# A change to a kernel

A Trainium2 kernel in raw Bass. Each change is traced through the code before it is run; then its result is given, and at the end why.

## The inputs

From the reference program:

~~~python
D_MODEL = 1024
BATCH = 1
SEQ = 256
DEPTH = 2
HEAD_DIM = 64
N_HEADS_A = 4
N_HEADS_B = 6
N_HEADS_C = 6
WIDTH_A = N_HEADS_A * HEAD_DIM
WIDTH_B = N_HEADS_B * HEAD_DIM
WIDTH_C = N_HEADS_C * HEAD_DIM
MIX_WIDTH = WIDTH_A + WIDTH_B + WIDTH_C
DIFF_DIM = HEAD_DIM // 2
ROPE_THETA = 500000.0
ROPE_FRACTION = 4
Q_BLOCK = 128
DILATED_CONFIGS = ((128, 1), (512, 4), (2048, 16))
SW_BLOCK = 64
GRID_W = 64
NA_ROWS_MAX = 8
NA_COLS = 16
D_FF_DENSE = 2816
N_EXPERTS = 8
TOP_K = 2
D_FF_EXPERT = 3584
N_DENSE = (DEPTH + 1) // 2
N_MOE = DEPTH // 2
DEEPNORM_ALPHA = (2 * DEPTH) ** 0.25
DEEPNORM_BETA = (8 * DEPTH) ** -0.25
LN_EPS = 1e-5
NEG = -1e30
kernel_name = 'hybrid_diff_dilated_natten_moe_encoder'
_drawn_inputs = setup_inputs
def setup_inputs(seed: int = 0) -> dict:
    key = jax.random.key(seed)
    ks = jax.random.split(key, 18)
    D = D_MODEL
    f32 = jnp.float32
    def nrm(k, shape, scale):
        return jax.random.normal(k, shape, f32) * scale
    col_scale = np.ones(3 * MIX_WIDTH, np.float32)
    off = 0
    for w in (WIDTH_A, WIDTH_B, WIDTH_C):
        col_scale[off + 2 * w: off + 3 * w] = DEEPNORM_BETA
        off += 3 * w
    return {
        'x': nrm(ks[0], (BATCH, SEQ, D), 1.0),
        'w_in': nrm(ks[1], (DEPTH, D, 3 * MIX_WIDTH), D ** -0.5) * jnp.asarray(col_scale),
        'w_out': nrm(ks[2], (DEPTH, MIX_WIDTH, D), MIX_WIDTH ** -0.5 * DEEPNORM_BETA),
        'beta_mix': 1.0 + nrm(ks[3], (DEPTH, MIX_WIDTH), 0.02),
        'diff_lambda': nrm(ks[4], (DEPTH, 4, DIFF_DIM), 0.1),
        'diff_norm_g': 1.0 + nrm(ks[5], (DEPTH, HEAD_DIM), 0.02),
        'na_rpb': nrm(ks[6], (DEPTH, N_HEADS_C, 2 * NA_ROWS_MAX - 1, 2 * NA_COLS - 1), 0.02),
        'ln1_g': 1.0 + nrm(ks[7], (DEPTH, D), 0.02),
        'ln1_b': nrm(ks[8], (DEPTH, D), 0.02),
        'ln2_g': 1.0 + nrm(ks[9], (DEPTH, D), 0.02),
        'ln2_b': nrm(ks[10], (DEPTH, D), 0.02),
        'ffn_w_gate': nrm(ks[11], (N_DENSE, D, D_FF_DENSE), D ** -0.5),
        'ffn_w_up': nrm(ks[12], (N_DENSE, D, D_FF_DENSE), D ** -0.5),
        'ffn_w_down': nrm(ks[13], (N_DENSE, D_FF_DENSE, D), D_FF_DENSE ** -0.5 * DEEPNORM_BETA),
        'moe_w_router': nrm(ks[14], (N_MOE, D, N_EXPERTS), D ** -0.5),
        'moe_w_gate': nrm(ks[15], (N_MOE, N_EXPERTS, D, D_FF_EXPERT), D ** -0.5),
        'moe_w_up': nrm(ks[16], (N_MOE, N_EXPERTS, D, D_FF_EXPERT), D ** -0.5),
        'moe_w_down': nrm(ks[17], (N_MOE, N_EXPERTS, D_FF_EXPERT, D), D_FF_EXPERT ** -0.5 * DEEPNORM_BETA),
    }
def setup_inputs(seed=0):
    import zlib
    import numpy as np
    out = dict(_drawn_inputs(seed))
    spreads = {}
    factors = {'beta_mix': 7.239, 'diff_lambda': 3.895, 'diff_norm_g': 8.0, 'na_rpb': 64.0}
    for name, (base, spread) in spreads.items():
        noise = np.random.default_rng([zlib.crc32(name.encode()), seed]).standard_normal(out[name].shape)
        drawn = base * np.exp(spread * noise) if base else spread * noise
        out[name] = __import__('jax').numpy.asarray(drawn.astype(out[name].dtype))
    for name, factor in factors.items():
        out[name] = (out[name] * factor).astype(out[name].dtype)
    return out
~~~

## The kernel

This version passes the check below. Parts that the changes do not touch are left out, as marked.

~~~python
from contextlib import ExitStack
import math
import numpy as np
import concourse.bass as bass
from concourse import mybir
P = 128
D = 1024
SEQ = 256
NT = SEQ // P
KT = D // P
DEPTH = 2
HD = 64
HA, HB, HC = 4, 6, 6
WA, WB, WC = HA * HD, HB * HD, HC * HD
# ... lines 15 to 18 left out
F_DENSE, F_EXP, NE = 2816, 3584, 8
# ... lines 20 to 23 left out
SMALL = P // 4
MAX_LARGE = min(NE, TOP * SEQ // (SMALL + 1))
CW = 512
# ... lines 27 to 31 left out
AX = mybir.AxisListType
QA, KA, VA = 0, WA, 2 * WA
QB, KB, VB = 3 * WA, 3 * WA + WB, 3 * WA + 2 * WB
QC, KC, VC = 3 * (WA + WB), 3 * (WA + WB) + WC, 3 * (WA + WB) + 2 * WC
# ... lines 36 to 41 left out
NH = 3
# ... lines 43 to 46 left out
U_OUT = D // 256
FFN_W = [CW] * (F_DENSE // CW) + [F_DENSE % CW]
U_FFN_COL = [2] * (F_DENSE // CW) + [1]
U_FFN = 2 * sum(U_FFN_COL) + F_DENSE // 256
BASE_IN = [0, U_IN + U_OUT + U_FFN]
BASE_OUT = [b + U_IN for b in BASE_IN]
BASE_FFN = BASE_OUT[0] + U_OUT
BASE_MOE = BASE_OUT[1] + U_OUT
WIDE = 2 * CW
NCH = 1 + (F_EXP - CW) // WIDE
PARTS = [2] + [4] * (NCH - 1)
HALVES_OF = [1] + [2] * (NCH - 1)
# ... lines 59 to 63 left out
GATHER_AT = 4
# ... lines 65 to 89 left out
TRIO, PAIR, REST = interleaved(2, 3), interleaved(1, 1), interleaved(0, 1)
U_TRIO, U_PAIR, U_REST = len(TRIO), len(PAIR), len(REST)
DUMMY = NE
AT_KEY, AT_LARGE, AT_TRIO, AT_PAIR, AT_REST = 24, 48, 49, 50, 51
# ... lines 94 to 158 left out
def encoder(nc, x, w_in, w_out, beta_mix, diff_lambda, diff_norm_g, na_rpb, ln1_g, ln1_b, ln2_g, ln2_b,
            ffn_w_gate, ffn_w_up, ffn_w_down, moe_w_router, moe_w_gate, moe_w_up, moe_w_down, table, out):
    ctx = ExitStack()
    with ctx:
        def sb(name, shape, dt=F32, scope=None):
            return (scope or ctx).enter_context(nc.sbuf_tensor(name, shape, dt))
        def sem(name):
            return ctx.enter_context(nc.semaphore(name))
        raw = sb("raw", [P, NR, UNIT])
# ... lines 168 to 175 stand in the diff
        tab = sb("tab", [P, TABLE_W])
        gain_a = sb("gain_a", [P, DEPTH, HD])
        router_parts = sb("router_parts", [P, KT, 2 * NE], F32R)
# ... lines 179 to 187 left out
        with ExitStack() as s:
            proj = sb("proj", [P, NT, QKV], scope=s)
            qk_hi = sb("qk_hi", [P, 2 * KT, SEQ], F32R, scope=s)
# ... lines 191 to 212 left out
        with ExitStack() as s:
            raw_last = sb("raw_last", [P, UNIT], scope=s)
            hT_hi = sb("hT_hi", [P, F_EXP // P, SEQ], F32R, scope=s)
            hT_lo = sb("hT_lo", [P, F_EXP // P, SEQ], F32R, scope=s)
            hid_last = sb("hid_last", [P, WIDE], scope=s)
# ... lines 218 to 232 left out
            first = sb("first", [P, NT, NE], scope=s)
# ... lines 234 to 236 left out
            gate = sb("gate", [P, 3, NT], scope=s)
# ... lines 238 to 243 left out
            order = sb("order", [P, NE], scope=s)
            place = sb("place", [P, NE], scope=s)
            counts = sb("counts", [P, 2], scope=s)
# ... lines 247 to 252 stand in the diff
            o, w = TABLE[name]
            v = tab[:, o:o + w]
            if len(shape) == 2:
                v = v.rearrange("p (a b) -> p a b", b=shape[1])
            return v
        ident = const("ident")
# ... lines 259 to 264 left out
        hi_done = sem("hi_done")
        lo_done = sem("lo_done")
        unit_used = sem("unit_used")
# ... lines 268 to 303 left out
        rstd_ready = sem("rstd_ready")
        ln_done = sem("ln_done")
        ln_half = sem("ln_half")
# ... lines 307 to 312 stand in the diff
        e_silu = sem("e_silu")
        e_hid = sem("e_hid")
        e_psum = sem("e_psum")
# ... lines 316 to 349 left out
        added = sem("added")
# ... lines 351 to 366 left out
        def gathers_behind(units):
            first = {-1 if units is REST else 0: 0}
# ... lines 369 to 383 left out
        def hidden_part(c, tt, h):
            at = TILE_AT[c] + 4 * h
            return (slice(None), slice(at, at + 4), slice(tt * P, (tt + 1) * P))
        def additions(units):
            adds = []
            for u, (who, i, kind, c, part) in enumerate(units):
# ... lines 390 to 392 left out
                    adds += [(spot + 1, 0, "S", i, q) for spot, quarters in scatter_units(units, i) for q in quarters]
            return [(u, who, i, q) for u, _, who, i, q in sorted(adds, key=lambda a: a[0:2])]
        def added_at(units, who, i, q):
# ... lines 396 to 401 stand in the diff
            pairs = [(h, h) for h in range(HA)] if kind == "a" else [(h, h + 1) for h in range(0, HB, 2)]
            GROUPS += [(seg, kind, qt, pair) for pair in pairs]
        NG = len(GROUPS)
        SEG_END = [max(i for i, g in enumerate(GROUPS) if g[0] == seg) + 1 for seg in range(len(SEGMENTS))]
# ... lines 406 to 420 left out
        QK_BANK = [2, 3, 0, 1, 2, 6, 7, 6]
        TOKEN_BANKS = (4, 5, 0, 1)
        MERGED_IN = {(10, 1): 0, (11, 1): 1}
# ... lines 424 to 429 stand in the diff
                return [(j, k) for j in range(4)]
            base, r = (4, k - 2) if k < 5 else (10, k - 5)
            if r < 2:
# ... lines 433 to 461 left out
        def _(sp):
            def load_tokens(tt):
                sp.dma_start(xtok[:, tt, :], x[0, tt * P:(tt + 1) * P, :]).then_inc(x_in[tt], 16)
            def load(n, src):
                if n >= NR:
                    sp.wait_ge(lo_done, n - NR + 1)
                fill(raw[:, n % NR, :], src, raw_in[n % NR], n == BASE_IN[0])
            def fill(to, src, landed, first):
                k = src.shape[1]
                to = to.rearrange("p (k n) -> p k n", k=k)
                if first:
                    sp.dma_start(to[:, 0:k // 2, :], src[:, 0:k // 2, :]).then_inc(first_in, 16)
                    sp.dma_start(to[:, k // 2:, :], src[:, k // 2:, :]).then_inc(landed, 16)
                else:
                    sp.dma_start(to, src).then_inc(landed, 16)
# ... lines 477 to 482 left out
            for l in range(DEPTH):
# ... lines 484 to 491 left out
                if l == 0:
                    cols = ffn_units(U_FFN_COL)
# ... lines 494 to 645 left out
        def _(act):
            act.dma_start(tab[:, 0:P], table[:, 0:P]).then_inc(ident_in, 16)
            def split_hi(n):
                act.wait_ge(raw_in[n % NR], 16 * (n // NR + 1))
                if n >= NH:
                    act.wait_ge(unit_used, n - NH + 1)
                nc.scalar.activation(w_hi[:, n % NH, :], raw[:, n % NR, :], ACT.Copy).then_inc(hi_done, 1)
            HALVES = (slice(0, UNIT // 2), slice(UNIT // 2, UNIT))
            def first_split_hi(n):
                act.wait_ge(first_in, 16)
                nc.scalar.activation(w_hi[:, n % NH, HALVES[0]], raw[:, n % NR, HALVES[0]], ACT.Copy).then_inc(first_hi, 1)
                act.wait_ge(raw_in[0], 16)
                nc.scalar.activation(w_hi[:, n % NH, HALVES[1]], raw[:, n % NR, HALVES[1]], ACT.Copy).then_inc(hi_done, 1)
            def static_split(n):
                if n < BASE_MOE:
                    split_hi(n)
            def transposed(rnd, tt):
                for half in range(2):
                    g = 2 * tt + half
                    act.wait_ge(t_psum, 4 * rnd + g + 1)
                    nc.scalar.activation(xT_hi[:, 4 * half:4 * half + 4, tt * P:(tt + 1) * P],
                                         bank[:, TOKEN_BANKS[g], :].rearrange("p (k t) -> p k t", t=P), ACT.Copy).then_inc(t_hi, 1)
            def qk_group(l, k):
                act.wait_ge(qk_psum, 8 * l + k + 1)
                nc.scalar.activation(qk_part(qk_hi, k), qk_psum_part(k), ACT.Copy).then_inc(qk_hi_in, 1)
            def merged_group(l, m):
                act.wait_ge(m_psum, N_MERGED * l + m + 1)
                nc.scalar.activation(merged_part(qk_hi, m), merged_psum_part(m), ACT.Copy).then_inc(m_hi, 1)
            def proj_copy(l, u, tt):
# ... lines 675 to 677 left out
                else:
                    act.wait_ge(unit_used, BASE_IN[l] + u + 1)
                nc.scalar.activation(proj[:, tt, j * CW:(j + 1) * CW], bank[:, 6 + tt, :],
                                     ACT.Copy).then_inc(proj_in, 1)
            def exps(l, a):
# ... lines 683 to 687 left out
                for i in range(2):
                    at = sum_column(kind, heads, i)
                    src = bank[:, 2 * (ga % 2) + i, 0:SEQ] if kind == "a" else score[:, ga % 2, i, :]
# ... lines 691 to 695 left out
            def prob_copy(l, a):
# ... lines 697 to 701 left out
                nc.scalar.activation(probT[:, ga % 2, 0:n, :], bank[:, 4, 0:n * P].rearrange("p (n q) -> p n q", q=P),
                                     ACT.Copy).then_inc(p_in, 1)
            def next_operand(rnd, n):
# ... lines 705 to 735 stand in the diff
                    transposed(0, 0)
                    act.dma_start(tab[:, P:], table[:, P:]).then_inc(consts_in, 16)
                    first_split_hi(0)
# ... lines 739 to 764 left out
                static_split(BASE_OUT[l] + 2)
# ... lines 766 to 774 left out
                static_split(BASE_OUT[l] + NH)
                merged_group(l, 3)
                prob_copy(l, 19)
                static_split(BASE_OUT[l] + 1 + NH)
                merged_group(l, 4)
# ... lines 780 to 786 stand in the diff
            act.wait_ge(led, 1)
            leader = act.value_load(lead[0:1, 0:1], min_val=0, max_val=NE - 1)
            act.wait_ge(pieces_in, 16 * NE)
            act.wait_ge(unit_used, BASE_MOE - NH + 1)
            nc.scalar.activation(w_hi[:, BASE_MOE % NH, HALVES[0]], first_piece(act.snap(leader * PIECE)), ACT.Copy).then_inc(first_hi, 1)
            act.wait_ge(diff_ready, 1)
            nc.scalar.activation(e_diff[:], top[:, 1, :], ACT.Exp).then_inc(diff_exped, 1)
            nc.scalar.activation(lam_exp[:], lam_exp[:], ACT.Silu)
# ... lines 795 to 798 left out
            def large_split(at, load, o, off, use):
                j, m = load[at[o]], BASE_MOE + o
                if o == 0 and at is LARGE_AT["trio"]:
                    act.wait_ge(block_in[0], 16)
                    nc.scalar.activation(w_hi[:, m % NH, HALVES[1]], block_buffer(0)[:, HALVES[1]], ACT.Copy).then_inc(hi_done, 1)
                    return
                act.wait_ge(block_in[j % NRE], 16 * (j // NRE + 1) + use)
                if o >= NH:
                    act.wait_ge(unit_used, BASE_MOE + at[o - NH] + 1 + off)
                elif at is LARGE_AT["trio"]:
                    act.wait_ge(unit_used, m - NH + 1)
                else:
                    act.wait_ge(unit_used, BASE_MOE + off)
                nc.scalar.activation(w_hi[:, m % NH, :], block_buffer(j), ACT.Copy).then_inc(hi_done, 1)
            def gathered_rows(item):
                act.wait_ge(rows_psum, item + 1)
                nc.scalar.activation(xg[:], bank[:, 5, 0:D // 4], ACT.Copy).then_inc(rows_in, 1)
            def gathered(item):
                act.wait_ge(gather_psum, item + 1)
                nc.scalar.activation(xs[:].rearrange("p (g a) j -> p a g j", a=2),
                                     bank[:, 5, D // 4:D // 2].rearrange("p (a g j) -> p a g j", a=2, j=SMALL),
                                     ACT.Copy).then_inc(g_in, 1)
            def small_half(c, kind, cs, used):
                act.wait_ge(unit_used, used)
# ... lines 823 to 826 left out
                nc.scalar.activation(hid_s[P // 2:P, c % 2, :], bank[P // 2:P, 6 if kind == "gate" else 7, :],
                                     ACT.Copy).then_inc(s_half, 1)
            def small_gate(c, cs):
                act.wait_ge(s_gate, cs + (c + 1))
                h = hid_s[0:SMALL * HALVES_OF[c], c % 2, :]
                nc.scalar.activation(h, h, ACT.Silu).then_inc(s_silu, 1)
            def small_hidden(c, cs):
                act.wait_ge(s_psum, cs + (c + 1))
                n = HALVES_OF[c]
                nc.scalar.activation(hs[:, TILE_AT[c]:TILE_AT[c] + 4 * n, :].rearrange("p (h k) j -> p k h j", h=n),
                                     bank[:, 5, 0:4 * n * SMALL].rearrange("p (k h j) -> p k h j", h=n, j=SMALL),
                                     ACT.Copy).then_inc(s_in, 1)
            def large_gate(c, tt, gb, eb, used):
                if tt == 0:
                    act.wait_ge(half_done, gb + (2 * c + 1))
                else:
                    act.wait_ge(unit_used, used)
# ... lines 844 to 846 left out
                nc.scalar.activation(hid_of[tt][:, 0:n * CW].rearrange("p (h n) -> p h n", h=n),
                                     bank[:, 2 * tt:2 * tt + n, :], ACT.Silu).then_inc(e_silu, 1)
            def large_hidden_hi(c, tt, h, eb):
                act.wait_ge(e_psum, eb + (group_number(c, tt, h) + 1))
                nc.scalar.activation(hT_hi[hidden_part(c, tt, h)],
                                     bank[:, 4, :].rearrange("p (k t) -> p k t", t=P), ACT.Copy).then_inc(e_hi, 1)
# ... lines 853 to 855 left out
            def run_units(units, at, load, off, use, large, small):
# ... lines 857 to 863 left out
                for u, (who, i, kind, c, part) in enumerate(units):
                    n = BASE_MOE + u
                    before = units[u - 1] if u else None
                    group = hidden_group(kind, c, part) if who == "L" else None
# ... lines 868 to 911 left out
        def _(dve):
# ... lines 913 to 929 left out
            def static_split(n):
                if n < BASE_MOE:
                    split_lo(n)
# ... lines 933 to 1009 left out
            def heads_out(l, seg):
                kind, qt = SEGMENTS[seg]
                c0, w, b0 = {"a": (QA, WA, 0), "b": (QB, WB, WA), "c": (QC, WC, WA + WB)}[kind]
                at = qt * WA if kind == "a" else 0
                return qt, c0, w, b0, bank[:, 5, at:at + w].rearrange("p (h d) -> p h d", d=HD)
            def squares(l, seg):
                qt, c0, w, b0, o = heads_out(l, seg)
# ... lines 1017 to 1022 left out
            def merge_a(l, seg):
                qt, c0, w, b0, o = heads_out(l, seg)
# ... lines 1025 to 1031 left out
                nc.vector.tensor_tensor(m, oa[:], rms_a[:].unsqueeze(2).broadcast_to([P, HA, HD]),
                                        ALU.mult).then_inc(merged, 1)
            def merge(l, seg):
                qt, c0, w, b0, o = heads_out(l, seg)
# ... lines 1036 to 1040 left out
                nc.vector.tensor_tensor(m, o, r.unsqueeze(2).broadcast_to([P, n, HD]), ALU.mult).then_inc(o_read, 1)
                dve.wait_ge(o_read, l * NSEG + seg + 1)
                mf = proj[:, qt, c0:c0 + w]
                nc.vector.tensor_tensor(mf, mf, row[:, b0:b0 + w], ALU.mult).then_inc(merged, 1)
            def norm_sums(ln, tt, v, banks=None, unit=0, between=None):
                for h in range(2):
                    vh = v[:, h * CW:(h + 1) * CW]
                    if banks:
# ... lines 1049 to 1051 left out
                        else:
                            dve.wait_ge(unit_used, unit + 1)
# ... lines 1054 to 1060 left out
                nc.vector.tensor_scalar(var_eps[:, tt:tt + 1], mean_var[:, tt, 1:2], EPS, None,
                                        ALU.add).then_inc(var_ready, 1)
            def normalise(ln, tt, v, gains):
# ... lines 1064 to 1068 left out
                nc.vector.scalar_tensor_tensor(v, v, rstd[:, tt:tt + 1], gains[:, 1, :],
                                               ALU.mult, ALU.add).then_inc(ln_done, 1)
            def normalise_halves(ln, tt, v, gains, between=None):
# ... lines 1072 to 1074 left out
                for h in halves:
                    link(nc.vector.scalar_tensor_tensor(v[:, h], v[:, h], mean_var[:, tt, 0:1], gains[:, 0, h],
                                                        ALU.subtract, ALU.mult))
                dve.wait_ge(rstd_ready, ln * NT + tt + 1)
                for h, ready in zip(halves, (ln_half, ln_done)):
                    nc.vector.scalar_tensor_tensor(v[:, h], v[:, h], rstd[:, tt:tt + 1], gains[:, 1, h],
                                                   ALU.mult, ALU.add).then_inc(ready, 1)
                if between:
                    between()
            def norm_and_operand(ln, banks, n, rnd):
# ... lines 1085 to 1087 left out
                norm_sums(ln, 1, xtok[:, 1, :], banks, n, None if router_next else lambda: transposed(rnd, 0))
                normalise_halves(ln, 1, xtok[:, 1, :], acc, (lambda: transposed(rnd, 0)) if router_next else None)
                transposed(rnd, 1)
# ... lines 1091 to 1122 stand in the diff
                    transposed(0, 0)
                    first_split_lo(0)
                    split_lo(1)
                    transposed(0, 1)
                    split_lo(2)
                for u in range(U_IN):
                    for tt in range(NT):
                        if (u, tt) == (1, 1):
# ... lines 1131 to 1133 left out
                            static_split(BASE_IN[l] + NH)
# ... lines 1135 to 1164 left out
                static_split(BASE_OUT[l] + 2)
# ... lines 1166 to 1172 left out
                static_split(BASE_OUT[l] + NH)
                merge(l, 5)
                static_split(BASE_OUT[l] + 1 + NH)
# ... lines 1176 to 1182 stand in the diff
            for tt in range(NT):
                for ch in range(2):
                    c = slice(ch * CW, (ch + 1) * CW)
                    nc.vector.tensor_scalar(acc[:, tt, c], xtok[:, tt, c], ALPHA, None,
                                            ALU.mult).then_inc(added, ADDED_0 // 4)
# ... lines 1188 to 1192 left out
            nc.vector.tensor_scalar(place[:], e8, -float(2 * NE), None, ALU.add)
            dve.wait_ge(logit_psum, 1)
            link(nc.vector.tensor_reduce(logit[:], bank[:, 6, 0:NT * 2 * NE].rearrange("p (t b e) -> p t e b", b=2, e=NE),
                                         AX.X, ALU.add))
# ... lines 1197 to 1214 left out
            nc.vector.tensor_scalar(lead[:], counts[:, 0:1], float(2 * NE), None, ALU.add).then_inc(led, 1)
# ... lines 1216 to 1243 left out
            nc.vector.tensor_tensor(top[:, 1, :], top[:, 1, :], top[:, 0, :], ALU.subtract).then_inc(diff_ready, 1)
            leader = dve.value_load(lead[0:1, 0:1], min_val=0, max_val=NE - 1)
            dve.wait_ge(first_hi, 2)
            nc.vector.tensor_tensor(w_lo[:, BASE_MOE % NH, HALVES[0]], first_piece(dve.snap(leader * PIECE)),
                                    w_hi[:, BASE_MOE % NH, HALVES[0]].bitcast(F32), ALU.subtract).then_inc(first_lo, 1)
# ... lines 1249 to 1340 left out
            def run_units(units, at, load, off, off_l, large, small, done):
# ... lines 1342 to 1346 left out
                def add_outputs(u):
                    which = {}
                    for k, (v, who, i, q) in enumerate(adds):
                        if v != u:
                            continue
                        if (who, i) not in which:
                            row = dve.snap(n_large + (small + i) + AT_KEY) if who == "S" else fix(large + i)
                            which[who, i] = dve.value_load(work[0:1, bass.ds(row, 1)], min_val=0,
                                                           max_val=DUMMY if who == "S" else NE - 1)
                        same = [a[3] for a in adds[0:k]]
# ... lines 1357 to 1361 left out
                for u, (who, i, kind, c, part) in enumerate(units):
                    used = off + (BASE_MOE + u + 1)
                    group = hidden_group(kind, c, part) if who == "L" else None
# ... lines 1365 to 1424 left out
        def _(pe):
# ... lines 1426 to 1438 left out
            def operand(rnd, src, ready, after=0):
                def transposed(tt):
                    transpose_tile(rnd, tt, lambda kt: src(tt, kt), lambda half: ready(tt, half))
                def high_ready(tt, half):
                    pe.wait_ge(t_hi, 4 * rnd + 2 * tt + half + 1)
                def low_ready(tt, half):
                    pe.wait_ge(t_lo, 4 * rnd + 2 * tt + half + 1)
                transposed(0)
                return (high_ready, low_ready), transposed, after
            def column_units(n, group, parts, width, xh, xl, tts, b0, off=0, tile_ready=None, next_tile=None,
                             after=0, halves=False):
                for tt in tts:
                    for g, part in enumerate(group):
                        if tile_ready:
                            tile_ready[0](tt, part)
                        if tt == tts[0] and halves:
                            pe.wait_ge(first_hi, 2)
                        elif tt == tts[0]:
                            pe.wait_ge(hi_done, n + g + 1 + off)
                        slot = (n + g) % NH
                        nk = KT // parts
                        wh = w_hi[:, slot, :].rearrange("p (k n) -> p k n", k=nk)
                        wl = w_lo[:, slot, :].rearrange("p (k n) -> p k n", k=nk)
                        t = slice(tt * P, (tt + 1) * P)
                        o = bank[:, b0 + tt, 0:width]
                        for k in range(nk):
                            kt = part * nk + k
                            if tt == tts[0] and halves and k == nk // 2:
                                pe.wait_ge(hi_done, n + g + 1 + off)
                            if tile_ready:
                                nc.tensor.matmul(o, xh[:, kt, t], wh[:, k, :], start=kt == 0, stop=False)
                            else:
                                with_hi(o, xh[:, kt, t], xl[:, kt, t], wh[:, k, :], kt == 0)
                        if tile_ready:
                            tile_ready[1](tt, part)
                            for k in range(nk):
                                nc.tensor.matmul(o, xl[:, part * nk + k, t], wh[:, k, :], start=False, stop=False)
                        if tt == tts[0]:
                            pe.wait_ge(lo_done, n + g + 1 + off)
                        for k in range(nk):
                            kt = part * nk + k
                            ins = nc.tensor.matmul(o, xh[:, kt, t], wl[:, k, :], start=False, stop=kt == KT - 1)
                        if tt == tts[-1]:
                            ins.then_inc(unit_used, 1)
                        if next_tile and g == after and tt != tts[-1]:
                            next_tile(tt + 1)
            def row_units(n, group, last, xh, xl, tts, banks, off=0, tile_ready=None, next_tile=None,
                          after=0):
                for tt in tts:
                    for g, i in enumerate(group):
                        if tile_ready:
                            tile_ready(tt, i * 4 // KT)
                        if tt == tts[0]:
                            pe.wait_ge(hi_done, n + g + 1 + off)
                        slot = (n + g) % NH
                        wh = w_hi[:, slot, :].rearrange("p (k n) -> p k n", k=4)
                        wl = w_lo[:, slot, :].rearrange("p (k n) -> p k n", k=4)
                        t = slice(tt * P, (tt + 1) * P)
                        for ch in range(2):
                            for k in range(2):
                                with_hi(bank[:, banks[2 * tt + ch], :], xh[:, 2 * i + k, t], xl[:, 2 * i + k, t],
                                        wh[:, 2 * k + ch, :], i == 0 and k == 0)
                        if tt == tts[0]:
                            pe.wait_ge(lo_done, n + g + 1 + off)
                        for ch in range(2):
                            for k in range(2):
                                ins = nc.tensor.matmul(bank[:, banks[2 * tt + ch], :], xh[:, 2 * i + k, t],
                                                       wl[:, 2 * k + ch, :], start=False, stop=i == last and k == 1)
                            if i == last and (tt, ch) != (tts[-1], 1):
                                ins.then_inc(bank_done, 1)
                        if tt == tts[-1]:
# ... lines 1510 to 1557 stand in the diff
                nk = KT // 2
                slot, t, o = n % NH, slice(tt * P, (tt + 1) * P), bank[:, b + tt, :]
                wh = w_hi[:, slot, :].rearrange("p (k n) -> p k n", k=nk)
                wl = w_lo[:, slot, :].rearrange("p (k n) -> p k n", k=nk)
                if tt == 0 and n == 0:
                    pe.wait_ge(first_hi, 1)
                elif tt == 0:
                    pe.wait_ge(hi_done, n + 1)
                for k in range(nk):
                    kt = part * nk + k
                    if tt == 0 and n == 0 and k == nk // 2:
                        pe.wait_ge(hi_done, n + 1)
                    if low_ready:
                        nc.tensor.matmul(o, xT_hi[:, kt, t], wh[:, k, :], start=kt == 0, stop=False)
# ... lines 1572 to 1579 left out
                if tt == 0:
                    pe.wait_ge(lo_done, n + 1)
                for k in range(nk):
                    kt = part * nk + k
                    ins = nc.tensor.matmul(o, xT_hi[:, kt, t], wl[:, k, :], start=False, stop=kt == KT - 1)
                if tt == NT - 1:
                    ins.then_inc(unit_used, 1)
                elif part == 1:
                    ins.then_inc(proj_psum, 1)
            def out_half(l, i, tt, middle=None):
                n, last = BASE_OUT[l] + i, U_OUT - 1
                slot, t = n % NH, slice(tt * P, (tt + 1) * P)
                wh = w_hi[:, slot, :].rearrange("p (k n) -> p k n", k=4)
                wl = w_lo[:, slot, :].rearrange("p (k n) -> p k n", k=4)
                if tt == 0:
                    pe.wait_ge(hi_done, n + 1)
# ... lines 1596 to 1603 left out
                if tt == 0:
                    pe.wait_ge(lo_done, n + 1)
# ... lines 1606 to 1611 left out
                if tt == NT - 1:
                    ins.then_inc(unit_used, 1)
# ... lines 1614 to 1653 left out
            def prob_transposes(l, a):
# ... lines 1655 to 1666 left out
                for j in range(NT * prob_matrices(kind)):
                    i, kt = j // NT, j % NT
# ... lines 1669 to 1689 left out
            for l in range(DEPTH):
                tile_ready, next_tile, after = operand(
                    2 * l, token_tile,
                    lambda tt, half: (pe.wait_ge((ln_half, ln_done)[half], 2 * NT * l + tt + 1 - NT) if l
# ... lines 1694 to 1744 left out
                pe.wait_ge(m_lo, N_MERGED * l + 5)
                out_half(l, 2, 1)
                out_half(l, 3, 1)
# ... lines 1748 to 1754 stand in the diff
                                     start=True, stop=True)
            pe.wait_ge(wr_split, 2)
            tile_ready, next_tile, _ = making
            def logits_hi(tt):
                for kt in range(KT):
                    if kt % (KT // 2) == 0:
                        tile_ready[0](tt, kt // (KT // 2))
                    nc.tensor.matmul(bank[:, 6, tt * 2 * NE:(tt + 1) * 2 * NE], xT_hi[:, kt, tt * P:(tt + 1) * P],
                                     router_parts[:, kt, :], start=kt == 0, stop=False)
            def logits_lo(tt):
                for kt in range(KT):
                    if kt % (KT // 2) == 0:
                        tile_ready[1](tt, kt // (KT // 2))
                    ins = nc.tensor.matmul(bank[:, 6, tt * 2 * NE:tt * 2 * NE + NE], xT_lo[:, kt, tt * P:(tt + 1) * P],
                                           router_parts[:, kt, 0:NE], start=False, stop=kt == KT - 1)
# ... lines 1770 to 1793 left out
            pe.wait_ge(added, ADDED_0)
# ... lines 1795 to 1840 left out
            def large_columns(m, c, part, off_l, bank_free, ends, middle):
                slot, nk, nh = m % NH, KT // PARTS[c], HALVES_OF[c]
                wh = w_hi[:, slot, :].rearrange("p (k n) -> p k n", k=nk)
                wl = w_lo[:, slot, :].rearrange("p (k n) -> p k n", k=nk)
                for tt in range(NT):
# ... lines 1846 to 1850 left out
                    for k in range(nk):
                        kt = part * nk + k
# ... lines 1853 to 1856 left out
                    for h in range(nh):
                        for k in range(nk):
                            kt = part * nk + k
# ... lines 1860 to 1890 left out
            def scatter(q):
                tt, ch = q // 2, q % 2
                half = slice(ch * 2 * SMALL, (ch + 1) * 2 * SMALL)
                nc.tensor.matmul(bank[:, SCATTER_BANKS[q], :], selT[half, tt, :], yo[half, :],
                                 start=True, stop=True).then_inc(scatter_psum, 1)
            def run_units(units, load, off, off_l, use, large, small, done):
# ... lines 1897 to 1924 left out
                for u, (who, i, kind, c, part) in enumerate(units):
                    m = BASE_MOE + ahead[u]
                    group = hidden_group(kind, c, part) if who == "L" else None
# ... lines 1928 to 1934 left out
                    if who == "L" and kind == "gate":
                        def bank_free(tt):
                            if c > 0:
                                pe.wait_ge(e_hid, gb + (2 * (c - 1) + tt + 1))
                            else:
                                pe.wait_ge(added, done + (added_at(units, "L", i - 1, 2 * tt + 1) if i else 0))
# ... lines 1941 to 1944 left out
                    elif who == "L" and kind == "up":
                        def bank_free(tt):
                            pe.wait_ge(e_silu, gb + (2 * c + tt + 1))
                        large_columns(m, c, part, off_l, bank_free, last_part(kind, c, part), None)
                    elif who == "L" and c < N_DOWN - 2:
                        def bank_free(tt, half):
                            if c == 0:
                                pe.wait_ge(e_hid, gb + (2 * (NCH - 1) + tt + 1))
# ... lines 1953 to 2031 left out
~~~

## The check

Each version is built for the chip and then run in the instruction-level simulator with its race detector on. The run must end, and the outputs must be finite and agree with the reference within bounds. A version can fail by a data race, a semaphore race, a deadlock, NaN or inf, wrong values, a read of memory that it has not written, or a refusal by the build. The simulator fills memory that was never written with NaN and refuses most reads of bytes that still belong to an earlier tile.

## Change 1, to the kernel above

~~~diff
--- before.py
+++ after.py
@@ -168,8 +168,8 @@
         w_hi = sb("w_hi", [P, NH, UNIT], F32R)
         w_lo = sb("w_lo", [P, NH, UNIT], F32R)
         xtok = sb("xtok", [P, NT, D])
-        xT_hi = sb("xT_hi", [P, KT, SEQ], F32R)
-        xT_lo = sb("xT_lo", [P, KT, SEQ], F32R)
+        xT = sb("xT", [P, KT, 2, SEQ], F32R)
+        xT_hi, xT_lo = xT[:, :, 0, :], xT[:, :, 1, :]
         row = sb("row", [P, D])
         acc = sb("acc", [P, NT, D])
         hid = row[:].rearrange("p (t n) -> p t n", t=NT)
@@ -247,6 +247,8 @@
             work_f = sb("work_f", [P, WORK_W], scope=s)
             lead = sb("lead", [P, 1], I32, scope=s)
         hid_of = (row, hid_last)
+        gateT = row[:].rearrange("p (j s) -> p j s", s=SEQ)
+        upT = hid_last[:].rearrange("p (j s) -> p j s", s=SEQ)
         bank = ctx.enter_context(nc.psum_tensor("bank", [P, 8, CW], F32))
         rpb_dram = nc.dram_tensor("rpb_scratch", [DEPTH, 2, HC, 6, P], F32)
         def const(name, *shape):
@@ -307,6 +309,8 @@
         silu_done = sem("silu_done")
         hid_done = sem("hid_done")
         h_psum = sem("h_psum")
+        tile_done = sem("tile_done")
+        tile_read = sem("tile_read")
         h_hi = sem("h_hi")
         h_lo = sem("h_lo")
         half_done = sem("half_done")
@@ -396,6 +400,14 @@
             return [a[1:] for a in additions(units)].index((who, i, q)) + 1
         def ffn_units(w_col):
             return [(c, kind, part, n) for c, n in enumerate(w_col) for kind in ("gate", "up") for part in range(n)]
+        def ffn_tiles(c):
+            return FFN_W[c] // P
+        def tile_bank(c, kind, j):
+            return TILE_BANKS[kind][j + (2 if kind == "up" and c == len(FFN_W) - 1 else 0)]
+        def tiles_before(c, kind):
+            return sum(2 * ffn_tiles(d) for d in range(1, c)) + (ffn_tiles(c) if kind == "up" else 0)
+        def ends_before(c, kind):
+            return sum(2 * (ffn_tiles(d) - 1) for d in range(1, c)) + (ffn_tiles(c) - 1 if kind == "up" else 0)
         SEGMENTS = [("a", 0), ("a", 1), ("b", 0), ("b", 1), ("c", 0), ("c", 1)]
         GROUPS = []
         for seg, (kind, qt) in enumerate(SEGMENTS):
@@ -424,6 +436,7 @@
         MIXED_BANKS = (7, 6, 0, 1)
         FFN_BANKS = (2, 3, 0, 1)
         GATE, UP = 2, 0
+        TILE_BANKS = {"gate": (6, 7, 2, 3), "up": (0, 1, 4, 5)}
         N_MERGED = 5
         def qk_tiles(k):
             if k < 2:
@@ -705,31 +718,37 @@
                 transposed(rnd, 0)
                 static_split(n + NH)
                 transposed(rnd, 1)
-            def hidden_hi(c, w, cb, tts, off_c=0):
-                act.wait_ge(h_psum, cb + c + 1 + off_c)
-                for tt in tts:
-                    n = w[c] // P
-                    b = 4 + tt if len(tts) > 1 else 4 + c % 2
-                    ins = nc.scalar.activation(hT_hi[:, 4 * c:4 * c + n, tt * P:(tt + 1) * P],
-                                               bank[:, b, 0:w[c]].rearrange("p (k t) -> p k t", t=P), ACT.Copy)
+            def hidden_hi(c):
+                n = ffn_tiles(c)
+                at = slice(4 * c, 4 * c + n)
+                if c == 0:
+                    act.wait_ge(h_psum, 1)
+                    for tt in range(NT):
+                        ins = nc.scalar.activation(hT_hi[:, at, tt * P:(tt + 1) * P],
+                                                   bank[:, 4 + tt, :].rearrange("p (k t) -> p k t", t=P), ACT.Copy)
+                else:
+                    act.wait_ge(hid_done, c + 1)
+                    ins = nc.scalar.activation(hT_hi[:, at, :], gateT[:, 0:n, :], ACT.Copy)
                 ins.then_inc(h_hi, 1)
-            def gate_up(ub, w, w_col, cb, tts, split, off=0, off_c=0):
-                cols = ffn_units(w_col)
+            def gate_up(ub):
+                cols = ffn_units(U_FFN_COL)
                 for u, (c, kind, part, parts) in enumerate(cols):
                     n = ub + u
-                    if kind == "gate" and part == parts - 1:
-                        act.wait_ge(unit_used, n + 1 + off)
-                        if cb + c > 0:
-                            act.wait_ge(h_psum, cb + c + off_c)
-                        for tt in tts:
-                            ins = nc.scalar.activation(hid[:, tt, 0:w[c]], bank[:, GATE + tt, 0:w[c]], ACT.Silu)
+                    if c == 0 and kind == "gate" and part == parts - 1:
+                        act.wait_ge(unit_used, n + 1)
+                        for tt in range(NT):
+                            ins = nc.scalar.activation(hid[:, tt, :], bank[:, GATE + tt, :], ACT.Silu)
                         ins.then_inc(silu_done, 1)
-                        if c > 0:
-                            hidden_hi(c - 1, w, cb, tts, off_c)
-                    split(n + NH)
+                    static_split(n + NH)
+                    if c > 0 and kind == "gate" and part == 0:
+                        hidden_hi(c - 1)
+                    if c > 0 and kind == "gate" and part == parts - 1:
+                        act.wait_ge(tile_read, tiles_before(c, "up"))
+                        g = gateT[:, 0:ffn_tiles(c), :]
+                        nc.scalar.activation(g, g, ACT.Silu).then_inc(silu_done, 1)
                 n = ub + len(cols)
-                split(n + NH)
-                hidden_hi(len(w) - 1, w, cb, tts, off_c)
+                static_split(n + NH)
+                hidden_hi(len(FFN_W) - 1)
                 return n
             for l in range(DEPTH):
                 if l == 0:
@@ -780,7 +799,7 @@
                 static_split(BASE_OUT[l] + 2 + NH)
                 next_operand(2 * l + 1, BASE_OUT[l] + U_OUT - 1)
                 if l == 0:
-                    n = gate_up(BASE_FFN, FFN_W, U_FFN_COL, 0, range(NT), static_split)
+                    n = gate_up(BASE_FFN)
                     for i in range(1, F_DENSE // 256 - 1):
                         static_split(n + i + NH)
                     next_operand(2 * (l + 1), BASE_FFN + U_FFN - 1)
@@ -1091,32 +1110,53 @@
                 if n + NH < BASE_MOE:
                     dve.wait_ge(lo_done, n + NH)
                     split_lo(n + NH)
-            def hidden_lo(c, w, cb, tts, off_c=0):
-                dve.wait_ge(h_hi, cb + c + 1 + off_c)
-                for tt in tts:
-                    n = w[c] // P
-                    b = 4 + tt if len(tts) > 1 else 4 + c % 2
-                    at = (slice(None), slice(4 * c, 4 * c + n), slice(tt * P, (tt + 1) * P))
-                    ins = nc.vector.tensor_tensor(hT_lo[at], bank[:, b, 0:w[c]].rearrange("p (k t) -> p k t", t=P),
-                                                  hT_hi[at].bitcast(F32), ALU.subtract)
+            def hidden_lo(c):
+                dve.wait_ge(h_hi, c + 1)
+                n = ffn_tiles(c)
+                if c == 0:
+                    for tt in range(NT):
+                        at = (slice(None), slice(0, n), slice(tt * P, (tt + 1) * P))
+                        ins = nc.vector.tensor_tensor(hT_lo[at], bank[:, 4 + tt, :].rearrange("p (k t) -> p k t", t=P),
+                                                      hT_hi[at].bitcast(F32), ALU.subtract)
+                else:
+                    at = slice(4 * c, 4 * c + n)
+                    ins = nc.vector.tensor_tensor(hT_lo[:, at, :], gateT[:, 0:n, :], hT_hi[:, at, :].bitcast(F32), ALU.subtract)
                 ins.then_inc(h_lo, 1)
-            def gate_up(ub, w, w_col, cb, tts, split, off=0, off_c=0):
-                cols = ffn_units(w_col)
+            def read_tiles(c, kind, to, used):
+                n = ffn_tiles(c)
+                for j in range(n):
+                    if j < n - 1:
+                        dve.wait_ge(tile_done, ends_before(c, kind) + j + 1)
+                    else:
+                        dve.wait_ge(unit_used, used)
+                    nc.vector.tensor_reduce(to[:, j, :], bank[:, tile_bank(c, kind, j), :].rearrange("p (h s) -> p s h", h=2),
+                                            AX.X, ALU.add).then_inc(tile_read, 1)
+            def gate_up(ub):
+                cols = ffn_units(U_FFN_COL)
                 for u, (c, kind, part, parts) in enumerate(cols):
                     n = ub + u
-                    if part == parts - 1 and kind == "up":
-                        dve.wait_ge(unit_used, n + 1 + off)
-                        dve.wait_ge(silu_done, cb + c + 1 + off_c)
-                        for tt in tts:
-                            ins = nc.vector.tensor_tensor(hid[:, tt, 0:w[c]], hid[:, tt, 0:w[c]],
-                                                          bank[:, UP + tt, 0:w[c]], ALU.mult)
+                    if c == 0 and kind == "up" and part == parts - 1:
+                        dve.wait_ge(unit_used, n + 1)
+                        dve.wait_ge(silu_done, 1)
+                        for tt in range(NT):
+                            ins = nc.vector.tensor_tensor(hid[:, tt, :], hid[:, tt, :], bank[:, UP + tt, :], ALU.mult)
                         ins.then_inc(hid_done, 1)
-                    split(n + NH)
-                    if part == parts - 1 and kind == "gate" and c > 0:
-                        hidden_lo(c - 1, w, cb, tts, off_c)
+                    if c > 0 and kind == "gate" and part == 0:
+                        hidden_lo(c - 1)
+                    if c > 0 and kind == "gate" and part == parts - 1:
+                        dve.wait_ge(h_lo, c)
+                        read_tiles(c, "gate", gateT, n + 1)
+                    if c > 0 and kind == "up" and part == parts - 1:
+                        dve.wait_ge(hid_done, c)
+                        read_tiles(c, "up", upT, n + 1)
+                        dve.wait_ge(tile_read, tiles_before(c + 1, "gate"))
+                        dve.wait_ge(silu_done, c + 1)
+                        g = gateT[:, 0:ffn_tiles(c), :]
+                        nc.vector.tensor_tensor(g, g, upT[:, 0:ffn_tiles(c), :], ALU.mult).then_inc(hid_done, 1)
+                    static_split(n + NH)
                 n = ub + len(cols)
-                split(n + NH)
-                hidden_lo(len(w) - 1, w, cb, tts, off_c)
+                static_split(n + NH)
+                hidden_lo(len(FFN_W) - 1)
                 return n
             for l in range(DEPTH):
                 if l == 0:
@@ -1176,7 +1216,7 @@
                 merged_group(l, 4)
                 norm_and_operand(2 * l, MIXED_BANKS, BASE_OUT[l] + U_OUT - 1, 2 * l + 1)
                 if l == 0:
-                    n = gate_up(BASE_FFN, FFN_W, U_FFN_COL, 0, range(NT), static_split)
+                    n = gate_up(BASE_FFN)
                     for i in range(1, F_DENSE // 256 - 2):
                         static_split(n + i + NH)
                     norm_and_operand(1, FFN_BANKS, BASE_FFN + U_FFN - 1, 2)
@@ -1510,48 +1550,59 @@
                             ins.then_inc(unit_used, 1)
                         if next_tile and g == after and tt != tts[-1]:
                             next_tile(tt + 1)
-            def feed_forward(ub, w, w_col, cb, xh, xl, tts, off=0, off_c=0, first=None, gathering=None, last_added=None):
-                def transposes(c):
-                    pe.wait_ge(hid_done, cb + c + 1 + off_c)
-                    if cb + c > 0:
-                        pe.wait_ge(h_lo, cb + c + off_c)
-                    for tt in tts:
-                        b = 4 + tt if len(tts) > 1 else 4 + c % 2
-                        for k in range(w[c] // P):
-                            ins = nc.tensor.transpose(bank[:, b, k * P:(k + 1) * P], hid[:, tt, k * P:(k + 1) * P], ident)
-                    ins.then_inc(h_psum, 1)
-                at = 0
-                for c, parts in enumerate(w_col):
-                    for kind in ("gate", "up"):
-                        if cb + c > 0:
-                            pe.wait_ge(silu_done if kind == "gate" else hid_done, cb + c + off_c)
-                        if c == 0 and kind == "up" and last_added is not None:
-                            pe.wait_ge(added, last_added)
-                        b0 = GATE if kind == "gate" else UP
-                        if at == 0 and first:
-                            column_units(ub, range(parts), parts, w[c], xh, xl, tts, b0, off, *first)
-                        else:
-                            for part in range(parts):
-                                column_units(ub + at + part, [part], parts, w[c], xh, xl, tts, b0, off)
-                        at += parts
-                        if kind == "gate" and c > 0:
-                            transposes(c - 1)
-                n_rows = sum(w) // 256
-                def bank_free(tt, half):
-                    if tt == 1:
-                        pe.wait_ge(hid_done, cb + len(w) + off_c)
-                for group in row_groups(n_rows, tts):
+            def first_transposes():
+                pe.wait_ge(hid_done, 1)
+                for tt in range(NT):
+                    for k in range(4):
+                        ins = nc.tensor.transpose(bank[:, 4 + tt, k * P:(k + 1) * P], hid[:, tt, k * P:(k + 1) * P], ident)
+                ins.then_inc(h_psum, 1)
+            def tile_units(n, c, kind, part, parts):
+                tiles, nk = ffn_tiles(c), KT // parts
+                wh = w_hi[:, n % NH, :].rearrange("p (k n) -> p k n", k=nk)
+                wl = w_lo[:, n % NH, :].rearrange("p (k n) -> p k n", k=nk)
+                pe.wait_ge(hi_done, n + 1)
+                for j in range(tiles):
+                    if part == 0 and c > 1:
+                        same = j + TILE_BANKS[kind].index(tile_bank(c, kind, 0))
+                        pe.wait_ge(tile_read, tiles_before(c - 1, kind) + same + 1)
+                    elif part == 0 and kind == "gate":
+                        pe.wait_ge(silu_done, 1)
+                    elif part == 0:
+                        pe.wait_ge(*((hid_done, 1) if j < 2 else (h_lo, 1)))
+                    for k in range(nk):
+                        kt = part * nk + k
+                        nc.tensor.matmul(bank[:, tile_bank(c, kind, j), :], wh[:, k, j * P:(j + 1) * P],
+                                         xT[:, kt, :, :].rearrange("p h s -> p (h s)"), start=kt == 0, stop=False)
+                pe.wait_ge(lo_done, n + 1)
+                for j in range(tiles):
+                    for k in range(nk):
+                        kt = part * nk + k
+                        ins = nc.tensor.matmul(bank[:, tile_bank(c, kind, j), 0:SEQ], wl[:, k, j * P:(j + 1) * P], xT_hi[:, kt, :],
+                                               start=False, stop=kt == KT - 1)
+                    if j == tiles - 1:
+                        ins.then_inc(unit_used, 1)
+                    elif part == parts - 1:
+                        ins.then_inc(tile_done, 1)
+            def feed_forward(ub, first):
+                cols = ffn_units(U_FFN_COL)
+                for u, (c, kind, part, parts) in enumerate(cols):
+                    if u == 0:
+                        column_units(ub, range(parts), parts, CW, xT_hi, xT_lo, range(NT), GATE, 0, *first)
+                    elif c == 0 and kind == "up":
+                        column_units(ub + u, [part], parts, CW, xT_hi, xT_lo, range(NT), UP)
+                    elif c > 0:
+                        tile_units(ub + u, c, kind, part, parts)
+                    if (c, kind, part) == (1, "gate", 0):
+                        first_transposes()
+                n_rows = F_DENSE // 256
+                for group in row_groups(n_rows, range(NT)):
                     i = group[0]
                     if i == 0:
-                        pe.wait_ge(silu_done, cb + len(w) + off_c)
-                    if i in (0, n_rows - 1 - (n_rows - 1) % 2):
-                        pe.wait_ge(h_lo, cb + (len(w) - 1 if i == 0 else len(w)) + off_c)
-                    row_units(ub + at + i, group, n_rows - 1, hT_hi, hT_lo, tts, FFN_BANKS, off,
-                              bank_free if i == 0 else None)
-                    if i == 0:
-                        transposes(len(w) - 1)
-                    if gathering and i == GATHER_AT:
-                        gathering()
+                        pe.wait_ge(tile_read, tiles_before(len(FFN_W) - 1, "gate"))
+                        pe.wait_ge(h_lo, len(FFN_W) - 1)
+                    if n_rows - 1 in group:
+                        pe.wait_ge(h_lo, len(FFN_W))
+                    row_units(ub + len(cols) + i, group, n_rows - 1, hT_hi, hT_lo, range(NT), FFN_BANKS)
             def row_groups(n, tts):
                 return [[i] for i in range(n)] if len(tts) == 1 else [[i] for i in range(n - 2)] + [[n - 2, n - 1]]
             def column_half(n, part, tt, b, middle=None, low_ready=None):
@@ -1748,7 +1799,7 @@
                 making = operand(2 * l + 1, token_tile,
                                  lambda tt, half: pe.wait_ge((ln_half, ln_done)[half], 2 * NT * l + tt + 1), 1)
                 if l == 0:
-                    feed_forward(BASE_FFN, FFN_W, U_FFN_COL, 0, xT_hi, xT_lo, range(NT), first=making)
+                    feed_forward(BASE_FFN, making)
             def idle_products(count):
                 for _ in range(count):
                     nc.tensor.matmul(bank[:, IDLE_BANK, :], qk_hi[:, 0, 0:P], qk_hi[:, 0:2, :].rearrange("p k t -> p (k t)"),
~~~

### Trace

1. The diff in order.
 - `xT_hi` and `xT_lo` become views of one `xT` [P, 8, 2, 256].
 - `gateT` is laid over `row` and `upT` over `hid_last`, both [P, 4, 256].
 - Semaphores `tile_done` and `tile_read` are added.
 - Helpers `ffn_tiles`, `tile_bank`, `tiles_before`, `ends_before` and `TILE_BANKS` are added.
 - ACT: `hidden_hi` and `gate_up` are rewritten.
 - DVE: `hidden_lo`, `read_tiles` and `gate_up` are rewritten.
 - PE: `first_transposes`, `tile_units` and `feed_forward` are rewritten.
 - Call sites are changed on all three engines.

2. Constants. `FFN_W` is five 512s and one 256, so tiles are 4,4,4,4,4,2 and there are 22 column units and 11 row units. `tiles_before` gives (1,gate)=0, (1,up)=4, (2,gate)=8, (5,gate)=32, (5,up)=34, (6,gate)=36. `ends_before` gives 0, 3, 6 for the first three groups, then (5,gate)=24 and (5,up)=25. PE increments `tile_done` only in the last part and only for j < tiles-1: three per full group, one in each group of chunk 5. The counts agree.

3. Arithmetic. The stationary operand is `wh[:, k, j*P:(j+1)*P]`, 128 by 128. The moving operand is `xT[:, kt, :, :]` flattened to 512 contiguous columns, high then low. Output is 128 hidden rows by 512 fp32, one 2 KiB bank. `wl` by `xT_hi` adds to columns 0:256. The reduction over h of `"p (h s) -> p s h"` gives whi·xhi + wlo·xhi + whi·xlo, the earlier three products. Only kt==0 has `start`, and each tile has its own bank; by the Trainium skill's PSUM page that start clears only this bank. Part 1 then accumulates rightly.

4. Layout. `gateT[:, j, s]` holds hidden row j*128+p of the chunk, which is what `hT_hi[:, 4c+j, s]` held after a transpose. Chunk 5 fills tiles 20 and 21, which row unit 10 reads. The strided `xT_hi` view keeps unit element steps inside a partition and suits the printed slices. Values hold.

5. Banks at chunk 1. Is gate bank 2 free? `silu_done` 1 follows both ACT reads of banks 2 and 3. Banks 6 and 7 were last read by the norm before `ln_done`, which the token transposes already awaited. Up tiles 0,1 (banks 0,1) wait `hid_done` 1, after the DVE product. Up tiles 2,3 (banks 4,5) wait `h_lo` 1, after `hidden_lo(0)`, itself behind `h_hi` 1. All readers are covered.

6. Banks later. Chunk 2 gate tile j waits `tile_read` j+1; up tile j waits 4+j+1. Chunk 5 up uses banks 4,5: index 2 gives same=j+2, so j=0 waits 28+3=31, the chunk 4 read of bank 4. Rows use 2,3,0,1 and wait `tile_read` 32, the end of chunk 4; chunk 5 sits in 6,7,4,5. While DVE reads tile j, PE writes j+1 in another bank. No collision appears.

7. Does `read_tiles(1, "gate")` overwrite `hid` under the PE transposes? DVE first waits `h_lo` 1; that follows `h_hi` 1, which follows `h_psum` 1 on the last transpose. The Trainium skill says matmuls complete in program order, so the single increment covers all eight. Closed.

8. Chunk 2 gate overwrites `gateT`: DVE waits `h_lo` 2, and `hidden_lo(1)` waited `h_hi` 2, so both readers are done. The in-place Silu waits `tile_read` 12 = 8+4. The DVE product waits `tile_read` 16 and `silu_done` 3. `upT` is rewritten only after `hid_done` c, the product that read it. Same-engine dependences have waits.

9. Deadlock at u=4 and 5. PE unit 4 needs `lo_done` from DVE's u=1. ACT splits ub+7 after unit 4, then waits `h_psum` 1; PE transposes need `hid_done` 1 from DVE u=3, done earlier. DVE at u=4 waits `h_hi` 1 before its split of ub+7, but unit 5 uses ub+5, split at u=2. DVE then drains tiles behind `tile_done` 1,2,3 and `unit_used` ub+6. ACT meets `tile_read` 4. No cycle.

10. Middle, u=8: DVE waits `h_hi` 2, ACT first needs unit 8 finished for its split of ub+11. PE unit 8 uses data split at u=5 and banks whose reads are 1 to 4, already done. Progress holds.

11. Tail. At u=20, ACT splits ub+23 after unit 20, does `hidden_hi(4)`, and waits `tile_read` 34, supplied by DVE before its split. At u=21 DVE waits `tile_done` 26, reads up, reaches 36, and meets `silu_done` 6. ACT's split of ub+25 needs row unit 22 done; that unit needs `h_lo` 5 and splits from u=19. It does not need `h_lo` 6, so no cycle. Group [9,10] waits `h_lo` 6 before hidden tiles 20 and 21; unit 8 stops at tile 17 and unit 9 at 19.

12. `feed_forward` branches: u=0 runs both parts of chunk 0 gate, u=1 does nothing, u=2,3 run up. `unit_used` rises once per unit, in `tile_units` on the last tile of either part. `column_units(..., GATE, 0, *first)` and the `row_units` call match their signatures.

13. `hid_last` in layer 0. It lies in the second scope behind `raw_last` (8 KiB) and two 28 KiB arrays, so at 64 to 68 KiB of the overlay, if nothing earlier intrudes. Formerly dense hidden data ended near 58 KiB. Could a layer 1 preload of the attention scope land there during the dense block? The omitted lines decide this; no printed line writes those bytes then. Layer 0 attention reads precede it through the norm, and layer 1 compute follows `h_lo` and `ln_done`.

14. `h_psum` now ends at 1, where it ended at 6. Printed waits ask only for 1. The reload of `row` for layer 1 is omitted, so whether it waits on a count that shrank is not shown.

15. Forecast: no printed place fails. The riskiest new access is the DVE write of `gateT` over `hid`, closed by `dve.wait_ge(h_lo, c)`. Residual risk lies in the hidden `row` reload and the reuse of `hid_last`. The version is expected to pass.

Verdict before the run: it passes the check (chance of passing: 74 in 100).

### Result

The version passed the check. It also gave the right result on a Trainium2 chip.

## Why change 1 passed

A near version failed with a data race:

~~~text
PsumBankConflict: PSUM bank conflict (core 0): PE WRITE(bank) and the earlier DVE READ(bank) both use PSUM bank 0, partitions 0-31, and nothing orders them: the earlier instruction is DVE instruction #236 and engine PE is only synchronized with DVE instructions through #232.
Prior Instruction I-4555 : DVE TensorReduce wait:S[tile_done]>=26 out=[dt.float32@hid_last_set:[[1024, 128], [1, 256]]] in=[dt.float32@bank_set:[[4096, 128], [1, 256], [256, 2]]] op=AluOpType.add axis=AxisListType.X  update:S[tile_read]++1
[cut]
~~~

From that version to this one:

~~~diff
--- before.py
+++ after.py
@@ -403,4 +403,6 @@
         def ffn_tiles(c):
             return FFN_W[c] // P
+        def tile_bank(c, kind, j):
+            return TILE_BANKS[kind][j + (2 if kind == "up" and c == len(FFN_W) - 1 else 0)]
         def tiles_before(c, kind):
             return sum(2 * ffn_tiles(d) for d in range(1, c)) + (ffn_tiles(c) if kind == "up" else 0)
@@ -1128,5 +1130,5 @@
                     else:
                         dve.wait_ge(unit_used, used)
-                    nc.vector.tensor_reduce(to[:, j, :], bank[:, TILE_BANKS[kind][j], :].rearrange("p (h s) -> p s h", h=2),
+                    nc.vector.tensor_reduce(to[:, j, :], bank[:, tile_bank(c, kind, j), :].rearrange("p (h s) -> p s h", h=2),
                                             AX.X, ALU.add).then_inc(tile_read, 1)
             def gate_up(ub):
@@ -1562,5 +1564,6 @@
                 for j in range(tiles):
                     if part == 0 and c > 1:
-                        pe.wait_ge(tile_read, tiles_before(c - 1, kind) + j + 1)
+                        same = j + TILE_BANKS[kind].index(tile_bank(c, kind, 0))
+                        pe.wait_ge(tile_read, tiles_before(c - 1, kind) + same + 1)
                     elif part == 0 and kind == "gate":
                         pe.wait_ge(silu_done, 1)
@@ -1569,5 +1572,5 @@
                     for k in range(nk):
                         kt = part * nk + k
-                        nc.tensor.matmul(bank[:, TILE_BANKS[kind][j], :], wh[:, k, j * P:(j + 1) * P],
+                        nc.tensor.matmul(bank[:, tile_bank(c, kind, j), :], wh[:, k, j * P:(j + 1) * P],
                                          xT[:, kt, :, :].rearrange("p h s -> p (h s)"), start=kt == 0, stop=False)
                 pe.wait_ge(lo_done, n + 1)
@@ -1575,5 +1578,5 @@
                     for k in range(nk):
                         kt = part * nk + k
-                        ins = nc.tensor.matmul(bank[:, TILE_BANKS[kind][j], 0:SEQ], wl[:, k, j * P:(j + 1) * P], xT_hi[:, kt, :],
+                        ins = nc.tensor.matmul(bank[:, tile_bank(c, kind, j), 0:SEQ], wl[:, k, j * P:(j + 1) * P], xT_hi[:, kt, :],
                                                start=False, stop=kt == KT - 1)
                     if j == tiles - 1:
~~~

The riskiest place is the hand-over from chunk 5 to the row products. `FFN_BANKS = (2, 3, 0, 1)`, and the first row unit waits for `tile_read` 32, `h_lo` 5 and its own weight splits, made at u=19. None of these covers chunk 5's own tile reads, numbers 33 to 36.

The version holds because `tile_bank` adds 2 for `kind == "up" and c == len(FFN_W) - 1`. Chunk 5 then uses gate banks 6, 7 and up banks 4, 5, all outside the row banks.

The near version indexed `TILE_BANKS[kind][j]`, so chunk 5's first up tile lay in bank 0. Its read waits `tile_done` 25+0+1 = 26, exactly the `TensorReduce` in the message, into `hid_last`. The PE write is not identified by name; it is likely row unit 0's second token tile, which writes bank 0 with no wait for read 35.

The moved tiles need a shifted guard: `same` is j+2, so PE waits `tile_read` 31 and 32, chunk 4's reads of banks 4 and 5. The deciding rule, from the message and the PSUM skill page, is that two engines' accesses to one bank and quadrant must be ordered. The same page says such a collision is an error on the chip. The near version's chip behaviour was not run; this version gave the right result there.

The trace in hindsight. The forecast was right. Step 6 decided it: wait 28+3 = 31 for chunk 5's up tile 0, row wait 32, chunk 5 in banks 6, 7, 4, 5. The near version differs in two of these: its up tile 0 waits 28+1 = 29 and chunk 5's up tiles lie in banks 0 and 1. The row wait is the same in both. Recounted: `tile_done` ends at 24+2 = 26, `tile_read` at 36, `silu_done` at 6. Step 13 rested on omitted lines and step 14 on the omitted reload of `row`. The passing run reported no race in either place, and the chip result was right, which settles both doubts for this program.

To carry over. When a change adds late readers of PSUM banks that the next phase reuses, compare the last chunk's banks with that phase's banks, and check that its wait count includes those reads or that the banks are disjoint. When a tile moves bank, check that its wait names the previous reader of the new bank.
